# A change to a kernel

A Trainium2 kernel in raw Bass. Each change is traced through the code before it is run; then its result is given, and at the end why.

## The inputs

From the reference program:

~~~python
D_MODEL = 2048
BATCH = 1
SEQ = 256
DEPTH = 1
D_MIX = D_MODEL
D_POOL = D_MIX // 2
POOL_WINDOWS = (2, 4, 8, 16)
N_POOL_GROUPS = len(POOL_WINDOWS)
POOL_GROUP = D_POOL // N_POOL_GROUPS
D_ATTN = D_MIX - D_POOL
HEAD_DIM = 128
N_HEADS = D_ATTN // HEAD_DIM
IDX_HEADS = 16
IDX_DIM = 64
TOPK_MAX = 256
Q_BLOCK = 128
D_FF = 5632
CONV_WIDTH = 3
EPS = 1e-6
D_IN = D_POOL + 3 * D_ATTN + IDX_HEADS * IDX_DIM + IDX_DIM + IDX_HEADS
DEPTH_2 = 2
N_MIXERS = 2
N_FOX_LAYERS = (DEPTH_2 + 1) // 2
N_RET_LAYERS = DEPTH_2 // 2
FOX_HEAD_DIM = 128
FOX_HEADS = D_MODEL // FOX_HEAD_DIM
FOX_WIDTH = FOX_HEADS * FOX_HEAD_DIM
FOX_BLOCK = 128
FOX_IN_COLS = 4 * FOX_WIDTH + FOX_HEADS
RET_QK_DIM = 256
RET_HEADS = D_MODEL // RET_QK_DIM
RET_V_DIM = 2 * RET_QK_DIM
RET_QK_WIDTH = RET_HEADS * RET_QK_DIM
RET_V_WIDTH = RET_HEADS * RET_V_DIM
RET_CHUNK = 128
RET_IN_COLS = 2 * RET_QK_WIDTH + 2 * RET_V_WIDTH
ROPE_BASE = 10000.0
LN_EPS = 1e-5
GN_EPS = 1e-6
QK_EPS = 1e-6
def setup_inputs(seed=0):
    out = dict(first_inputs(seed))
    for name, value in second_inputs(seed + 1).items():
        if name != "x":
            out[name + "_2"] = value
    return out
def setup_inputs(seed=0):
    import zlib
    import numpy as np
    out = dict(_drawn_inputs(seed))
    spreads = {}
    factors = {'pool_scale': 4.675,
     'q_norm_g': 8.0,
     'k_norm_g': 8.0,
     'ffn_norm_g': 4.061,
     'conv_b': 8.0,
     'fox_b_f_2': 3.858,
     'fox_q_gain_2': 8.0,
     'fox_k_gain_2': 8.0}
    for name, (base, spread) in spreads.items():
        noise = np.random.default_rng([zlib.crc32(name.encode()), seed]).standard_normal(out[name].shape)
        drawn = base * np.exp(spread * noise) if base else spread * noise
        out[name] = jnp.asarray(drawn.astype(out[name].dtype))
    for name, factor in factors.items():
        out[name] = (out[name] * factor).astype(out[name].dtype)
    return out
~~~

## The kernel

This version passes the check below. Parts that the changes do not touch are left out, as marked.

~~~python
import numpy as np
import concourse.bass as bass
from concourse import mybir
from contextlib import ExitStack
F32 = mybir.dt.float32
F32R = mybir.dt.float32r
ALU = mybir.AluOpType
ACT = mybir.ActivationFunctionType
AX = mybir.AxisListType.X
P = 128
S = 256
TOK = S // P
D = 2048
KT = D // P
COL = 512
KC = 2
CH = KT // KC
NOUT = D // COL
# ... lines 19 to 38 left out
D_FF = 5632
PAIRS = D_FF // COL
# ... lines 41 to 44 left out
RET_PAIR = 2
RET_GROUPS = RET_HEADS // RET_PAIR
ALPHA = (2.0 * 2) ** 0.25
RAW = 4
# ... lines 49 to 55 stand in the diff
OUT_PARTS = ((0, 0, D // 2), (0, D // 2, D // 2), (1, 0, D // 2), (1, D // 2, COL), (1, 3 * COL, COL))
L1_CHUNKS = 16 + 2 + 16 + 24 + 16 + 24 + 8 + 8
L1_BLOCKS = 2 + 1 + 2 + 3 + 8 + 3 + 4 + 8
FFN_IN, FFN_OUT = 2 * CH, NOUT * 2
FOX_IN, FOX_OUT = 4 * CH, NOUT * 2
RET_IN, RET_OUT = 6 * CH, NOUT * 4
FFN_0 = L1_CHUNKS
FOX_0 = FFN_0 + PAIRS * (FFN_IN + FFN_OUT)
RET_0 = FOX_0 + 1 + FOX_GROUPS * (FOX_IN + FOX_OUT)
TOTAL = RET_0 + RET_GROUPS * (RET_IN + RET_OUT)
FFN_B = L1_BLOCKS
FOX_B = FFN_B + PAIRS * 6 + 4
RET_B = FOX_B + 1 + FOX_GROUPS * 8 + 4
class Count:
    def __init__(self, base, per=0, i=None):
        self.base, self.per, self.i = base, per, i
    def at(self, k=0, times=1):
        v = (self.base + k) * times
        return v if self.i is None else self.i * (self.per * times) + v
    def plus(self, k):
        return Count(self.base + k, self.per, self.i)
    def over(self, n):
        return Count(self.base // n, self.per // n, self.i)
    def some(self):
        return self.i is not None or self.base > 0
def constants():
# ... lines 82 to 86 left out
    for g, w in enumerate(POOL_W):
        for q in range(S):
            lo = max(q + 1 - w, 0)
# ... lines 90 to 107 left out
def mixers_kernel(nc, x, x_cols, w_in_narrow, fox_w_forget, w_in, pool_w, w_out, w_up, w_down, fox_w_in, fox_b_f, fox_w_out,
                  ret_w_in, ret_w_out, ln_gain, ln_bias, vectors, taps,
                  ident_d, causal_d, poolband_d, rotary_d, decay_d, out):
    ctx = ExitStack()
    with ctx:
        def sb(name, shape, dt=F32):
            return ctx.enter_context(nc.sbuf_tensor(name, shape, dt))
        def sem(name):
            return ctx.enter_context(nc.semaphore(name))
# ... lines 117 to 124 stand in the diff
        z = sb("z", [P, 6, TOK, COL])
        squares_out = z[:, 0:4, :, :].rearrange("p b t c -> p (b t c)").rearrange("p (t d) -> p t d", t=TOK)
        qk = sb("qk", [P, TOK, 8, HD])
        tmp = sb("tmp", [P, 4 * COL])
# ... lines 129 to 139 left out
        ident = sb("ident_sb", [P, P])
        causal = sb("causal_sb", [P, 3 * P])
        ones = sb("ones", [P, P])
        rot = sb("rot", [P, 2, TOK, P])
        cols = sb("cols", [P, 4, P])
# ... lines 145 to 152 left out
        rs = sb("rs", [P, TOK])
# ... lines 154 to 164 left out
        kwT, wT, diag, rbc = (spare[:, (2 + k) * S:(3 + k) * S] for k in range(4))
# ... lines 166 to 171 left out
        arena = sb("arena", [P, 6144])
        def part(at, *shape):
            n = int(np.prod(shape))
            names = "abc"[:len(shape)]
# ... lines 176 to 192 stand in the diff
        hi_done, lo_done = sem("hi_done"), sem("lo_done")
        used = sem("used")
        drained = [sem("drained0"), sem("drained1")]
        x_full, c_full = [sem(f"x_full{k}") for k in range(len(X_PARTS))], sem("c_full")
# ... lines 197 to 201 left out
        xt_mm, xt_hi, xt_lo = sem("xt_mm"), sem("xt_hi"), sem("xt_lo")
# ... lines 203 to 208 left out
        d_full, rbc_mm, rbc_sb, ki_part, ki_full, w_full = (sem(n) for n in (
# ... lines 210 to 220 left out
        want, got, added, pc = sem("power_want"), sem("power_got"), sem("power_added"), sem("power_const")
        W_RET = 4 + FOX_GROUPS + 1
        class Att:
            def __init__(self, p):
                self.normed = sem(p + "normed")
                self.gated = sem(p + "gated")
                self.tanh = sem(p + "tanh")
# ... lines 228 to 233 left out
                self.y_mm, self.y_hi, self.y_lo = sem(p + "y_mm"), sem(p + "y_hi"), sem(p + "y_lo")
        att, fox = Att("att_"), Att("fox_")
        r_rot, r_gated, r_tanh = sem("r_rot"), sem("r_gated"), sem("r_tanh")
        r_chain, r_rot_chain, fox_norm = sem("r_chain"), sem("r_rot_chain"), sem("fox_norm")
# ... lines 238 to 245 stand in the diff
        fox_in_v, fox_out_v = tiles(fox_w_in[0]), tiles(fox_w_out[0])
        ret_in_v, ret_out_v = tiles(ret_w_in[0]), tiles(ret_w_out[0])
        def block_out(eng, blk):
            eng.wait_ge(drained[blk.base % 2], blk.plus(2).over(2).at())
        def all_out(eng, blk):
            eng.wait_ge(drained[0], blk.plus(1).over(2).at())
            eng.wait_ge(drained[1], blk.over(2).at())
        def parts(g):
            j = g.base - (TOTAL - HELD)
            if g.i is None and 0 <= j < HELD - SPLIT:
# ... lines 256 to 261 stand in the diff
        @block.sync
        def _(sp):
            def chunk(g, src, kk=KC, n=COL):
                if g.base >= RAW or g.i is not None:
                    sp.wait_ge(lo_done, g.at(1 - RAW))
                slot = g.base % RAW
                sp.dma_start(raw[:, slot, 0:kk * n].rearrange("p (k c) -> p k c", k=kk), src)\
                    .then_inc(raw_full[slot], 16)
            def in_block(g, w_v, c0, n=COL, kk=KC, first=0):
                for c in range(first, KT // kk):
                    chunk(g.plus(c), w_v[:, c * kk:(c + 1) * kk, bass.ds(c0, n)], kk, n)
                return g.plus(KT // kk)
            def out_blocks(g, w_v, k0, kt):
                for n in range(NOUT):
                    for c in range(kt // KC):
                        chunk(g.plus(n * (kt // KC) + c),
                              w_v[:, bass.ds(k0 + c * KC, KC), n * COL:(n + 1) * COL])
                return g.plus(NOUT * kt // KC)
# ... lines 280 to 316 left out
            per = FFN_IN + FFN_OUT
# ... lines 318 to 328 left out
            per = FOX_IN + FOX_OUT
# ... lines 330 to 342 left out
            per = RET_IN + RET_OUT
# ... lines 344 to 356 left out
        def _(pool):
# ... lines 358 to 413 left out
            for t in range(TOK):
                pool.wait_ge(row_var, t + 1)
                var = row_stat[:, t, 2:3] if t == 0 else mv[:, 1, 1:2]
                nc.gpsimd.tensor_tensor(row_stat[:, t, 2:3], var, pconst[:, 1:2], ALU.add)\
                    .then_inc(row_eps, 1)
                pool.wait_ge(row_eps, t + 1)
                nc.gpsimd.tensor_tensor(row_stat[:, t, 3:4], row_stat[:, t, 2:3], pconst[:, 2:3], ALU.pow)\
                    .then_inc(row_pow, 1)
        @block.tensor
# ... lines 423 to 429 stand in the diff
                for k in range(kk):
                    if halves:
                        if g.base == 0 and k == 0:
                            pe.wait_ge(first_lo, 2)
                        elif g.base == 0:
                            pe.wait_ge(xt_lo, 1)
                            pe.wait_ge(lo_done, 1)
                        elif k == 0:
                            pe.wait_ge(lo_done, RET_0 + 1)
                            pe.wait_ge(ln_first_lo, 1)
                        else:
                            pe.wait_ge(xt_lo, 25)
                    wh = w_hi[:, slot, k * n:(k + 1) * n]
                    wl = w_lo[:, slot, k * n:(k + 1) * n]
# ... lines 444 to 450 stand in the diff
                done.then_inc(used, 1)
            def in_block(g, blk, step, slot, n=COL, kk=KC, build=None, hook=True):
                par = blk.base % 2
                if blk.plus(-1).some():
                    pe.wait_ge(drained[par], blk.over(2).at())
                for c in range(KT // kk):
                    halves = build in (0, 3) and c == 0
                    if build is not None and not halves:
                        pe.wait_ge(xt_lo, 8 * build + c + 1)
                    chunk(g.plus(c), par, x_hi, x_lo, c * kk, c == 0, c == KT // kk - 1, kk, n, halves)
                    ahead = 2 if build == 3 else 4
                    if build and c + ahead < 8:
                        xt(build, c + ahead)
                    step(slot + c)
            def out_slot(g, blk, y0, kt, s, y=(y_hi, y_lo)):
                per = kt // KC
                nb, c = s // per, s % per
                par = (blk.base + nb) % 2
                if c == 0:
                    pe.wait_ge(drained[par], blk.plus(nb).over(2).at())
                chunk(g.plus(s), par, *y, y0 + c * KC, c == 0, c == per - 1)
            def out_blocks(g, blk, y0, kt, step, slot, y=(y_hi, y_lo)):
                for s in range(NOUT * kt // KC):
                    out_slot(g, blk, y0, kt, s, y)
                    step(slot + s)
            def xt(phase, j):
# ... lines 477 to 496 left out
            def last_rows(g, blk, y0):
                par, slot = blk.base % 2, g.base % SPLIT
# ... lines 499 to 508 left out
            def last_out(g, blk, y0, phase):
                for s in range(NOUT):
                    if phase == 3 and s == NOUT - 1:
                        last_rows(g.plus(s), blk.plus(s), y0)
                        continue
                    out_slot(g, blk, y0, 2, s)
                    if phase < 3 and s >= 2:
                        xt(phase, 2 * s - 4)
                        xt(phase, 2 * s - 3)
            def narrow_block(g, blk, n, kk):
                par = blk.base % 2
                pe.wait_ge(drained[par], blk.over(2).at())
                o = acc[par][0][:, 0:S]
                for c in range(KT // kk):
                    pe.wait_ge(lo_done, g.at(c + 1))
                    slot = (g.base + c) % SPLIT
# ... lines 525 to 585 left out
                def step(s):
                    for h in range(GROUP):
                        if s - stride * h in ATT_AT:
                            att_step(A, ATT_AT[s - stride * h], n.plus(h), h, group, blk0)
# ... lines 590 to 612 left out
            def indexer(s):
# ... lines 614 to 631 left out
                elif s < 16:
                    for h in range(min(16, 2 * (s - 5)), min(16, 2 * (s - 5) + 2)):
# ... lines 634 to 638 left out
                        half = slice(64 * (h % 2), 64 * (h % 2) + 64)
# ... lines 640 to 645 left out
            def pool_step(s):
                if s < 8:
# ... lines 648 to 660 left out
                    mm(o[:, P:S], u[:, 1, :], band[:, c + S:c + 3 * P], False, True).then_inc(pd_mm, 1)
# ... lines 662 to 671 left out
            for b in range(3):
                in_block(Count(34 + 8 * b), Count(5 + b), pool_step, 8 * b)
            pe.wait_ge(py_lo, 8)
            out_blocks(Count(58), Count(8), 0, 4, none, 0)
            out_blocks(Count(66), Count(12), 4, 4, none, 0)
            step = att_slots(att, Count(0), Count(0), Count(8))
            for b in range(3):
                in_block(Count(74 + 8 * b), Count(16 + b), step, 8 * b)
# ... lines 680 to 720 stand in the diff
                    pe.wait_ge(xt_lo, 24)
                    for t in range(TOK):
                        done = nc.tensor.transpose(M[0][:, t * 16:(t + 1) * 16], cT[:, t * P:(t + 1) * P],
                                                   ident[0:FOX_HEADS, 0:FOX_HEADS])
                    done.then_inc(f_mm, 1)
            in_block(Count(FOX_0), Count(FOX_B), none, 0, build=2)
            forget_block(Count(FOX_0 + 8), Count(FOX_B + 1))
            for b in range(1, 4):
                in_block(Count(FOX_0 + 1 + 8 * b), Count(FOX_B + 1 + b), forget, 8 * b)
            per = FOX_IN + FOX_OUT
            def fox_group(i):
                last = i is None
# ... lines 733 to 739 left out
                pe.wait_ge(fox.y_lo, n.at(4))
# ... lines 741 to 786 left out
                def step(s):
                    for h in range(RET_PAIR):
                        if s - stride * h in RET_AT:
                            ret_step(RET_AT[s - stride * h], n.plus(h), h, group, blk0)
# ... lines 791 to 798 left out
            per = RET_IN + RET_OUT
# ... lines 800 to 846 left out
        def _(act):
            def a_(o, i_, f, **kw):
                return nc.scalar.activation(o, i_, f, **kw)
# ... lines 850 to 860 left out
            def drain(g, blk, zb, free=(), rms=False):
                act.wait_ge(used, g.at())
                for s, v in free:
                    act.wait_ge(s, v)
                par = blk.base % 2
                for t in range(TOK):
                    done = a_(z[:, zb, t, :], acc[par][t][:], ACT.Copy, **({"scale": rs[:, t:t + 1]} if rms else {}))
                done.then_inc(drained[par], 1)
# ... lines 869 to 927 left out
            def slots(g, n, step, s0=0):
                for s in range(s0, s0 + n):
                    split(g, s - s0 + LEAD)
                    step(s)
# ... lines 932 to 954 left out
                def step(s):
                    for h in range(GROUP):
                        m, r = n.plus(h), s - stride * h
                        if r in (0, 2, 3):
                            att_step(A, {0: "E", 2: "P", 3: "C"}[r], m, h, gq, gk)
                        elif r == 5:
                            act.wait_ge(A.y_mm, m.at(1))
                            a_(y_hi[:, y0 + h, :], M[3][:, 0:S], ACT.Copy, scale=half).then_inc(A.y_hi, 1)
# ... lines 963 to 1014 left out
            def pool_step(s):
                if s < 8:
                    act.wait_ge(pd_mm, s + 1)
                    a_(poolT[:, s, :], M[2 + s % 2][:, 0:S], ACT.Copy).then_inc(pd_sb, 1)
# ... lines 1019 to 1024 left out
            drain(Count(42), Count(5), 0, [(idx_mm, 4)], rms=True)
            slots(Count(42), 8, pool_step, 8)
            drain(Count(50), Count(6), 1, rms=True)
            slots(Count(50), 8, pool_step, 16)
            drain(Count(58), Count(7), 2, [(pd_mm, 8)], rms=True)
            slots(Count(58), 8, none)
            act.wait_ge(b_full, 16)
            slots(Count(66), 8, none)
            step = att_slots(att, Count(0), G_Q, G_K, 0, 1.0)
            slots(Count(74), 8, step)
            drain(Count(82), Count(16), 0, [(att.normed, 1)], rms=True)
            slots(Count(82), 8, step, 8)
            drain(Count(90), Count(17), 1, rms=True)
# ... lines 1038 to 1092 stand in the diff
            def forget(s):
                if s == 8:
                    act.wait_ge(used, FOX_0 + 9)
                    a_(fT[:, 3, :], acc[(FOX_B + 1) % 2][0][FORGET_LO:FORGET_LO + FOX_HEADS, 0:S], ACT.Copy)\
                        .then_inc(f_copied, 1)
                if s == 9:
                    block_out(act, Count(FOX_B + 1))
                    a_(fT[:, 1, :], fT[:, 0, :], ACT.Abs).then_inc(f_abs, 1)
                    act.wait_ge(f_abs, 1)
                    a_(fT[:, 1, :], fT[:, 1, :], ACT.Exp, scale=-1.0).then_inc(f_exp, 1)
                    act.wait_ge(f_exp, 1)
                    a_(fT[:, 2, :], fT[:, 1, :], ACT.Ln, bias=1.0).then_inc(f_log, 1)
            def tanh_gate(gated, zb, t_sem, n, blk):
                block_out(act, blk)
                if n.some():
                    act.wait_ge(gated, n.at())
# ... lines 1109 to 1115 left out
            per = FOX_IN + FOX_OUT
# ... lines 1117 to 1133 left out
            def ln_squares_of(nb):
                if nb == 0:
                    act.wait_ge(ln_shift, 1)
                for t in range(TOK):
# ... lines 1138 to 1141 left out
                    done = a_(z[:, (4, 5, 0, 1)[nb], t, :], res[:, t, nb * COL:(nb + 1) * COL], ACT.Square, scale=D ** -0.5,
                              bias=ln_stat[:, 0, t:t + 1], accum_out=ln_squares[:, t, nb:nb + 1])
# ... lines 1144 to 1180 left out
            per = RET_IN + RET_OUT
            def ret_group(i, tail):
# ... lines 1183 to 1185 left out
                free = {0: [(r_rot, i)], 2: [(r_o_mm, i * 2 - 1)], 3: [(r_o_mm, i * 2)], 4: [(r_t, i * 2)]}
# ... lines 1187 to 1197 left out
            a_(z[:, 0:2, :, :].rearrange("p b t c -> p (b t c)"), res[:, 0, :], ACT.Square, scale=D ** -0.5,
               bias=row_stat[:, 0, 1:2], accum_out=row_stat[:, 0, 2:3]).then_inc(row_var, 1)
        @block.vector
        def _(v):
            V = nc.vector
            def link(ins):
                dve_n[0] += 1
                ins.then_inc(dve, 1)
                v.wait_ge(dve, dve_n[0])
            class Chain:
                def __init__(self, s, n, per):
                    self.s, self.n, self.per, self.k = s, n, per, 0
                def link(self, ins):
                    self.k += 1
                    ins.then_inc(self.s, 1)
                    v.wait_ge(self.s, self.n.at(0, self.per) + self.k)
            def split(g, k):
# ... lines 1215 to 1218 left out
                a = g.base % SPLIT
                if g.i is None and g.base == FOX_0 + 8:
                    w = w_hi[:, a, :].rearrange("p (k c) -> p k c", c=FORGET_PAD)
                    r = raw[:, g.base % RAW, :].rearrange("p (k c) -> p k c", c=FORGET_PAD)
                    V.tensor_tensor(w[:, :, FORGET_LO:FORGET_LO + FOX_HEADS], r[:, :, 0:FOX_HEADS],
                                    w[:, :, 0:FOX_HEADS], ALU.subtract).then_inc(lo_done, 1)
# ... lines 1225 to 1231 stand in the diff
                v.wait_ge(drained[1 - par], blk.plus(1).over(2).at())
                for t in range(TOK):
                    c = slice(nb * COL, (nb + 1) * COL)
# ... lines 1235 to 1247 stand in the diff
                        if kt > KC:
# ... lines 1249 to 1255 stand in the diff
                    step(s0 + s)
            def xt_out(phase, j):
                v.wait_ge(xt_hi, 8 * phase + j + 1)
                xl = x_lo[:, 2 * j:2 * j + 2, :]
                xh = x_hi[:, 2 * j:2 * j + 2, :]
                if phase >= 2:
                    V.tensor_tensor(xl.rearrange("p k s -> p (k s)"), M[j % 4][:] if phase == 2 else tq[:, j % 2, :],
                                    xh.rearrange("p k s -> p (k s)"), ALU.subtract).then_inc(xt_lo, 1)
# ... lines 1264 to 1269 left out
                done.then_inc(xt_lo, 1)
# ... lines 1271 to 1290 left out
            def slots(g, n, step=lambda s: None, s0=0):
                for s in range(s0, s0 + n):
                    split(g, s - s0 + LEAD)
                    step(s)
# ... lines 1295 to 1330 left out
            def att_slots(A, n, y0, forget, head0, mask, stride=STRIDE):
                def one(h, r):
# ... lines 1333 to 1373 left out
                def step(s):
                    for h in range(GROUP):
                        one(h, s - stride * h)
# ... lines 1377 to 1490 left out
            def pool_step(s):
                topk(s)
                if 8 <= s < 16:
                    t = s - 8
                    v.wait_ge(py_hi, t + 1)
                    V.scalar_tensor_tensor(y_lo[:, t, :], M[t % 2][:, 0:S], gains[:, G_POOL + t:G_POOL + t + 1],
                                           y_hi[:, t, :], ALU.mult, ALU.subtract).then_inc(py_lo, 1)
            slots(Count(34), 24, pool_step)
            def norm_step(A, link, zr, s0, k, at=(0, 1, 3, 4)):
                def step(s):
                    if s - s0 in at:
                        norm_qk(A, link, at.index(s - s0), zr, k)
                return step
            def both(one, two):
                def step(s):
                    one(s)
                    two(s)
                return step
            out_slots(Count(58), Count(8), 4, norm_step(att, link, Count(6), 0, Count(1), (0, 2, 4, 6)))
            out_slots(Count(66), Count(12), 4)
            slots(Count(74), 24, both(att_slots(att, Count(0), 0, False, 0, pen),
                                      norm_step(att, link, Count(17), 18, Count(2))))
# ... lines 1513 to 1565 stand in the diff
            v.wait_ge(xt_mm, 16)
            for t in range(TOK):
                done = V.tensor_scalar(res[:, t, :], res[:, t, :], ALPHA, None, ALU.mult)
            link(done)
            slots(g.plus(8), 1)
            v.wait_ge(used, FOX_0 + 9)
            V.memset(fT[:, 4, :], 0.0)
            par = (FOX_B + 1) % 2
            v.wait_ge(f_copied, 1)
            V.scalar_tensor_tensor(fT[:, 0, :], acc[par][0][0:FOX_HEADS, 0:S], bfc[:, 0:1], fT[:, 3, :],
                                   ALU.add, ALU.add).then_inc(drained[par], 1)
            block_out(v, Count(FOX_B + 1))
            def forget(s):
                if s == 10:
                    v.wait_ge(f_log, 1)
                    link(V.scalar_tensor_tensor(fT[:, 3, :], fT[:, 0, :], 0.0, fT[:, 2, :], ALU.min, ALU.subtract))
                    V.tensor_tensor_scan(cT, fT[:, 3, :], fT[:, 4, :], 0.0, ALU.add, ALU.add).then_inc(c_ready, 1)
# ... lines 1583 to 1596 left out
            per = FOX_IN + FOX_OUT
# ... lines 1598 to 1823 left out
~~~

## The check

Each version is built for the chip and then run in the instruction-level simulator with its race detector on. The run must end, and the outputs must be finite and agree with the reference within bounds. A version can fail by a data race, a semaphore race, a deadlock, NaN or inf, wrong values, a read of memory that it has not written, or a refusal by the build. The simulator fills memory that was never written with NaN and refuses most reads of bytes that still belong to an earlier tile.

## Change 1, to the kernel above

~~~diff
--- before.py
+++ after.py
@@ -49,7 +49,6 @@
 SPLIT = 4
 LEAD = SPLIT - 1
 STRIDE, TAIL_STRIDE = 5, 2
-FFN_AT, FFN_TAIL_AT = (0, 2, 4, 6), (0, 2, 4, 7)
 TAIL = 3 * TAIL_STRIDE + 6
 HALF_AT = 8
 RET_STRIDE, RET_TAIL_STRIDE = 10, 8
@@ -117,8 +116,8 @@
         raw = sb("raw", [P, RAW, KC * COL])
         w_hi = sb("w_hi", [P, SPLIT, KC * COL], F32R)
         w_lo = sb("w_lo", [P, SPLIT, KC * COL], F32R)
-        x_hi = sb("x_hi", [P, KT, S], F32R)
-        x_lo = sb("x_lo", [P, KT, S], F32R)
+        x_both = sb("x_both", [P, 2, KT, S], F32R)
+        x_hi, x_lo = x_both[:, 0, :, :], x_both[:, 1, :, :]
         y_hi = sb("y_hi", [P, 8, S], F32R)
         y_lo = sb("y_lo", [P, 8, S], F32R)
         res = sb("res", [P, TOK, D])
@@ -176,17 +175,18 @@
             kw = dict(zip(names, shape))
             return arena[:, at:at + n].rearrange(f"p ({' '.join(names)}) -> p {' '.join(names)}", **kw)
         qiT, poolT, pw = part(0, 8, S), part(2048, 8, S), part(4096, 8, 256)
-        up = part(0, 2, 2, S + 2)
-        cg, cg2, cg3 = part(1032, 2, 2, S), part(2056, 2, 2, S), part(3080, 2, 2, S)
-        th, act_t, act_r = part(4104, 2, S), part(4616, 2, S), part(5128, 2, S)
+        up = [part(a * 4 * (S + 2), 4, S + 2) for a in range(2)]
+        conv = [part(2064 + a * 4 * S, 4, S) for a in range(2)]
+        th = part(4112, 4, S)
         gbc = part(0, 2, D)
         xT = part(0, KT, S)
         decay_rows = arena[:, 0:FOX_HEADS * S]
         c_dram = nc.dram_tensor("forget_sums", [FOX_HEADS, S], F32)
         rp = arena[:, 4096:6144]
-        acc = [[ctx.enter_context(nc.psum_tensor(f"acc{b}{t}", [P, COL], F32)) for t in range(TOK)]
-               for b in range(2)]
-        M = [ctx.enter_context(nc.psum_tensor(f"mix{b}", [P, COL], F32)) for b in range(4)]
+        acc_banks = ctx.enter_context(nc.psum_tensor("acc", [P, 4, COL], F32))
+        mix_banks = ctx.enter_context(nc.psum_tensor("mix", [P, 4, COL], F32))
+        acc = [[acc_banks[:, 2 * b + t, :] for t in range(TOK)] for b in range(2)]
+        M = [mix_banks[:, b, :] for b in range(4)]
         G_ATT, G_FFN, G_POOL, G_Q, G_K, G_FQ, G_FK, G_LG, G_LB = 0, 16, 32, 40, 41, 42, 43, 44, 60
         VECTORS = 76
         raw_full = [sem(f"raw_full{k}") for k in range(RAW)]
@@ -238,8 +238,11 @@
         dec_full, ln_full = sem("dec_full"), sem("ln_full")
         r_qk_mm, r_qk_sb, r_s_mm, r_st, r_o_mm = (sem("r_" + n) for n in ("qk_mm", "qk_sb", "s_mm", "st", "o_mm"))
         r_t, r_y, r_y_mm, r_hi, r_lo = (sem("r_" + n) for n in ("t", "y", "y_mm", "hi", "lo"))
-        u_mm, u_aff, u_c1, u_conv, u_tanh, u_r, u_act, u_hi, u_lo = (sem("u_" + n) for n in (
-            "mm", "aff", "c1", "conv", "tanh", "r", "act", "hi", "lo"))
+        u_copied, u_up, u_aff, u_c1, u_conv = ([sem(f"u_{n}{a}") for a in range(2)]
+                                               for n in ("copied", "up", "aff", "c1", "conv"))
+        u_tanh, u_r, u_act, u_hi, u_lo = (sem("u_" + n) for n in ("tanh", "r", "act", "hi", "lo"))
+        def flat(a):
+            return a.rearrange("p f s -> p (f s)")
         def tiles(w):
             return w.rearrange("(k p) c -> p k c", p=P)
         w_in_v, w_out_v, w_up_v, w_down_v = tiles(w_in), tiles(w_out), tiles(w_up), tiles(w_down)
@@ -256,6 +259,8 @@
                 hi, lo, k = (y_hi, y_lo, 4 * j) if j < 2 else (x_hi, x_lo, 4 * j)
                 return (a[:, k:k + 4, :].rearrange("p k s -> p (k s)") for a in (hi, lo))
             return w_hi[:, g.base % SPLIT, :], w_lo[:, g.base % SPLIT, :]
+        def ffn_banks(odd):
+            return (acc_banks, mix_banks) if odd else (mix_banks, acc_banks)
         def row_bank(nb):
             return acc[nb // 2][nb % 2][:]
         block = ctx.enter_context(nc.Block())
@@ -423,7 +428,7 @@
         def _(pe):
             def mm(o, l, r, start, stop):
                 return nc.tensor.matmul(o, l, r, start=start, stop=stop)
-            def chunk(g, b, lhs_hi, lhs_lo, k0, first, last, kk=KC, n=COL, halves=False):
+            def chunk(g, b, lhs_hi, lhs_lo, k0, first, last, kk=KC, n=COL, halves=False, banks=None):
                 if not halves:
                     pe.wait_ge(lo_done, g.at(1))
                 slot = g.base % SPLIT
@@ -444,7 +449,7 @@
                     for t in range(TOK):
                         xh = lhs_hi[:, k0 + k, t * P:(t + 1) * P]
                         xl = lhs_lo[:, k0 + k, t * P:(t + 1) * P]
-                        o = acc[b][t][:, 0:n]
+                        o = acc[b][t][:, 0:n] if banks is None else banks[:, 2 * b + t, :]
                         mm(o, xh, wh, first and k == 0, False)
                         mm(o, xh, wl, False, False)
                         done = mm(o, xl, wh, False, last and k == kk - 1)
@@ -680,41 +685,67 @@
             pe.wait_ge(att.y_lo, 4)
             step = att_slots(att, Count(4), Count(1), Count(19), TAIL_STRIDE)
             att_tail(Count(98), Count(19), 0, step, 4, (att.y_lo, 8), 1)
-            def ffn_slots(pair, blk0, starts=FFN_AT):
-                def step(s):
-                    if s in starts:
-                        f = starts.index(s)
-                        if f == 0:
-                            all_out(pe, blk0)
-                        for a in range(2):
-                            for t in range(TOK):
-                                c = a * S + t * P
-                                done = nc.tensor.transpose(M[f][:, c:c + P], z[:, a, t, f * P:(f + 1) * P], ident[:])
-                        done.then_inc(u_mm, 1)
-                return step
-            in_block(Count(FFN_0), Count(FFN_B), none, 0, build=1)
-            in_block(Count(FFN_0 + 8), Count(FFN_B + 1), none, 8)
+            def columns_block(g, free, banks, step, build=False):
+                for c in range(CH):
+                    if build:
+                        pe.wait_ge(xt_lo, 8 + c + 1)
+                    pe.wait_ge(lo_done, g.at(c + 1))
+                    slot = (g.base + c) % SPLIT
+                    for half in range(2):
+                        if c == 0:
+                            for blk in free[half]:
+                                block_out(pe, blk)
+                        for k in range(KC):
+                            kt = c * KC + k
+                            for f in (2 * half, 2 * half + 1):
+                                at = slice(k * COL + f * P, k * COL + (f + 1) * P)
+                                o = banks[:, f, :].rearrange("p (a s) -> p a s", a=2)
+                                if kt > 0:
+                                    mm(o[:, 0, :], w_lo[:, slot, at], x_hi[:, kt, :], False, False)
+                                done = mm(o, w_hi[:, slot, at], x_both[:, :, kt, :], kt == 0, kt == KT - 1)
+                                if kt == 0:
+                                    mm(o[:, 0, :], w_lo[:, slot, at], x_hi[:, kt, :], False, False)
+                    done.then_inc(used, 1)
+                    if build and c + 4 < 8:
+                        xt(1, c + 4)
+                    step(c)
+            def down(g, blk, y0, banks, kt):
+                per = kt // KC
+                for s in range(NOUT * per):
+                    nb, c = s // per, s % per
+                    if c == 0:
+                        block_out(pe, blk.plus(nb - 2 if nb >= 2 else -2))
+                    chunk(g.plus(s), nb % 2, y_hi, y_lo, y0 + c * KC, c == 0, c == per - 1, banks=banks)
+            def scales(s):
+                if s == 4:
+                    block_out(pe, Count(FFN_B))
+                    pe.wait_ge(d_full, 2)
+                    mm(acc[0][0][:, 0:S], ones[:], diag, True, True).then_inc(rbc_mm, 1)
+            B = Count(FFN_B)
+            columns_block(Count(FFN_0), [[B.plus(-2)], [B.plus(-1)]], acc_banks, none, True)
+            columns_block(Count(FFN_0 + 8), [[], []], mix_banks, scales)
             per = FFN_IN + FFN_OUT
-            def ffn_pair(i, last):
-                g = Count(FFN_0 + FFN_IN - per, per, i) if not last else Count(FOX_0 - 2 * FFN_OUT - FFN_IN)
-                blk = Count(FFN_B + 2 - 6, 6, i) if not last else Count(FOX_B - 14)
-                pair = Count(-1, 1, i) if not last else Count(PAIRS - 2)
-                step = ffn_slots(pair, blk)
-                in_block(g, blk, step, 0)
-                in_block(g.plus(8), blk.plus(1), step, 8)
-                pe.wait_ge(u_lo, pair.at(1, 4))
-                step = none
-                if last:
-                    step = ffn_slots(Count(PAIRS - 1), blk.plus(2), FFN_TAIL_AT)
-                out_blocks(g.plus(16), blk.plus(2), 0, 4, step, 0)
-                return step
-            with pe.Fori(1, PAIRS - 1) as i:
-                ffn_pair(i, False)
-            step = ffn_pair(None, True)
-            pe.wait_ge(u_lo, 4 * PAIRS - 2)
-            out_blocks(Count(FOX_0 - FFN_OUT), Count(FOX_B - 8), 4, 2, step, 8)
-            pe.wait_ge(u_lo, 4 * PAIRS)
-            last_out(Count(FOX_0 - 4), Count(FOX_B - 4), 6, 2)
+            def ffn_pair(g, blk, pair, odd, first=False):
+                gate_banks, value_banks = ffn_banks(odd)
+                if first:
+                    pe.wait_ge(rbc_sb, 2)
+                    columns_block(g, [[blk.plus(-2)], []], gate_banks, none)
+                    columns_block(g.plus(8), [[blk.plus(-1)], []], value_banks, none)
+                else:
+                    columns_block(g, [[blk.plus(-5)], []], gate_banks, none)
+                    columns_block(g.plus(8), [[blk.plus(-2)], [blk.plus(-1)]], value_banks, none)
+                pe.wait_ge(u_lo, pair)
+                down(g.plus(16), blk.plus(2), 0 if odd else 4, gate_banks, 4)
+            ffn_pair(Count(FFN_0 + FFN_IN), B.plus(2), 1, True, True)
+            with pe.Fori(2, PAIRS - 1, 2) as i:
+                for d in range(2):
+                    ffn_pair(Count(FFN_0 + FFN_IN + (d - 1) * per, per, i), Count(FFN_B + 2 + (d - 1) * 6, 6, i),
+                             Count(d, 1, i).at(), d == 1)
+            ffn_pair(Count(FOX_0 - 2 * FFN_OUT - FFN_IN), Count(FOX_B - 14), PAIRS - 1, False)
+            pe.wait_ge(u_lo, PAIRS)
+            down(Count(FOX_0 - FFN_OUT), Count(FOX_B - 8), 0, acc_banks, 2)
+            pe.wait_ge(u_lo, PAIRS + 1)
+            last_out(Count(FOX_0 - 4), Count(FOX_B - 4), 2, 2)
             def forget(s):
                 if s == 11:
                     pe.wait_ge(c_ready, 1)
@@ -1038,55 +1069,90 @@
             slots(Count(90), 8, step, 16)
             drain(Count(98), Count(18), 2, [(att.o_mm, 4)], rms=True)
             att_tail(Count(98), att_slots(att, Count(4), G_Q, G_K, 4, 1.0, TAIL_STRIDE))
-            def ffn_slots(pair, y0=0, starts=FFN_AT):
-                def tile(f):
-                    return Count(pair.base * 4 + f, pair.per * 4, pair.i)
-                def tap(a, f, j):
-                    c = pair.at(0, 4) + (a * D_FF // P + f)
-                    return cols[:, j, bass.ds(c, 1)]
-                def one(f, r):
-                    n, b = tile(f), f % 2
-                    if r == 0:
-                        act.wait_ge(u_mm, n.at(1))
-                        if f >= 2:
-                            act.wait_ge(u_act, n.at(-1))
-                        p2 = M[f][:].rearrange("p (a s) -> p a s", a=2)
-                        a_(up[:, b, :, 2:S + 2], p2, ACT.Copy)
-                        for a in range(2):
-                            done = a_(cg[:, b, a, :], M[f][:, a * S:(a + 1) * S], ACT.Identity,
-                                      scale=tap(a, f, 2), bias=tap(a, f, 3))
-                        done.then_inc(u_aff, 1)
-                    elif r == 1:
-                        act.wait_ge(u_conv, n.at(1))
-                        a_(th[:, b, :], cg3[:, b, 0, :], ACT.Tanh, scale=0.5).then_inc(u_tanh, 1)
-                    elif r == 2:
-                        act.wait_ge(u_act, n.at(1))
-                        a_(y_hi[:, y0 + f, :], act_t[:, b, :], ACT.Copy).then_inc(u_hi, 1)
+            def tap(pair, a, f, j):
+                c = pair.at(0, 4) + (a * D_FF // P + f)
+                return cols[:, j, bass.ds(c, 1)]
+            def copy_out(g, pair, a, banks):
+                act.wait_ge(used, g.at())
+                if pair.some():
+                    act.wait_ge(u_conv[a], pair.at(0, 2))
+                a_(up[a][:, :, 2:S + 2], banks[:, :, S:2 * S], ACT.Copy).then_inc(u_copied[a], 1)
+            def affine(pair, a, fs):
+                act.wait_ge(u_up[a], pair.at(1))
+                if pair.some():
+                    act.wait_ge(*((u_act, pair.at()) if a == 0 else (u_lo, pair.at())))
+                for f in fs:
+                    done = a_(conv[a][:, f, :], up[a][:, f, 2:S + 2], ACT.Identity, scale=tap(pair, a, f, 2),
+                              bias=tap(pair, a, f, 3))
+                    if f % 2 == 1:
+                        done.then_inc(u_aff[a], 1)
+            def tanh(pair):
+                act.wait_ge(u_conv[0], pair.at(0, 2) + 2)
+                a_(flat(th), flat(conv[0]), ACT.Tanh, scale=0.5).then_inc(u_tanh, 1)
+            def high(n, y0, f=0, nf=4):
+                act.wait_ge(u_act, n.at(1))
+                a_(flat(y_hi[:, y0 + f:y0 + f + nf, :]), flat(conv[1][:, f:f + nf, :]), ACT.Copy).then_inc(u_hi, 1)
+            def gate_part(pair, g, odd):
                 def step(s):
-                    for f in reversed(range(4)):
-                        one(f, s - starts[f])
+                    if s == 0:
+                        copy_out(g, pair, 0, ffn_banks(odd)[0])
+                    elif s in (1, 2):
+                        affine(pair, 0, (2 * s - 2, 2 * s - 1))
+                    elif s == 5:
+                        tanh(pair)
                 return step
+            def value_part(pair, g, odd):
+                def step(s):
+                    if s == 0:
+                        copy_out(g, pair, 1, ffn_banks(odd)[1])
+                    elif s in (1, 2):
+                        affine(pair, 1, (2 * s - 2, 2 * s - 1))
+                    elif s == 6:
+                        high(pair, 4 if odd else 0)
+                return step
+            def first_pair(s):
+                if s == 0:
+                    copy_out(Count(FFN_0 + 16), Count(0), 1, mix_banks)
+                elif s in (1, 2):
+                    affine(Count(0), s - 1, range(4))
+                elif s == 4:
+                    tanh(Count(0))
+                elif s == 7:
+                    high(Count(0), 0)
+            def last_value(s):
+                if s == 0:
+                    copy_out(Count(FOX_0 - 2 * FFN_OUT), Count(PAIRS - 1), 1, ffn_banks(False)[1])
+                elif s in (1, 2):
+                    affine(Count(PAIRS - 1), 1, (2 * s - 2, 2 * s - 1))
+                elif s in (4, 6):
+                    high(Count(PAIRS - 1 + (s - 4) // 2), 0, s - 4, 2)
+            def scales(s):
+                if s == 0:
+                    copy_out(Count(FFN_0 + 8), Count(0), 0, acc_banks)
+                elif s == 4:
+                    act.wait_ge(rbc_mm, 2)
+                    a_(rbc, acc[0][0][:, 0:S], ACT.Copy).then_inc(rbc_sb, 1)
             g = Count(FFN_0)
             first_block(1, g)
-            act.wait_ge(got, 4)
-            drain(g.plus(8), Count(FFN_B), 0, rms=True)
-            slots(g.plus(8), 8, none)
-            drain(g.plus(16), Count(FFN_B + 1), 1, rms=True)
+            slots(g.plus(8), 8, scales)
             per = FFN_IN + FFN_OUT
-            def ffn_pair(i, tail=none):
-                g = Count(FFN_0 + FFN_IN - per, per, i)
-                blk = Count(FFN_B + 2 - 6, 6, i)
-                step = ffn_slots(Count(-1, 1, i))
-                slots(g, 8, step)
-                drain(g.plus(8), blk, 0, [(u_mm, i * 4)], rms=True)
-                slots(g.plus(8), 8, step, 8)
-                drain(g.plus(16), blk.plus(1), 1, rms=True)
-                slots(g.plus(16), 8, tail)
-            with act.Fori(1, PAIRS - 1) as i:
-                ffn_pair(i)
-            step = ffn_slots(Count(PAIRS - 1), 4, FFN_TAIL_AT)
-            ffn_pair(PAIRS - 1, step)
-            slots(Count(FOX_0 - FFN_OUT), 8, step, 8)
+            pair = Count(1)
+            g = Count(FFN_0 + FFN_IN)
+            slots(g, 8, first_pair)
+            slots(g.plus(8), 8, gate_part(pair, g.plus(8), True))
+            slots(g.plus(16), 8, value_part(pair, g.plus(16), True))
+            with act.Fori(2, PAIRS - 1, 2) as i:
+                for d in range(2):
+                    g = Count(FFN_0 + FFN_IN + (d - 1) * per, per, i)
+                    slots(g, 8, none)
+                    slots(g.plus(8), 8, gate_part(Count(d, 1, i), g.plus(8), d == 1))
+                    slots(g.plus(16), 8, value_part(Count(d, 1, i), g.plus(16), d == 1))
+            pair = Count(PAIRS - 1)
+            g = Count(FOX_0 - 2 * FFN_OUT - FFN_IN)
+            slots(g, 8, none)
+            slots(g.plus(8), 8, gate_part(pair, g.plus(8), False))
+            slots(g.plus(16), 8, last_value)
+            slots(Count(FOX_0 - FFN_OUT), 8, none)
             g = Count(FOX_0)
             first_block(2, g)
             drain(g.plus(8), Count(FOX_B), 0)
@@ -1225,7 +1291,7 @@
                     return
                 hi, lo = parts(g)
                 V.tensor_tensor(lo, raw[:, g.base % RAW, :], hi, ALU.subtract).then_inc(lo_done, 1)
-            def add_out(g, blk, nb, sums_too=False):
+            def add_out(g, blk, nb, sums_too=False, banks=None):
                 par = blk.base % 2
                 v.wait_ge(used, g.at())
                 v.wait_ge(drained[par], blk.over(2).at())
@@ -1235,13 +1301,14 @@
                     if sums_too:
                         done = add_and_sum(t, nb, acc[par][t][:])
                     else:
-                        done = V.tensor_tensor(res[:, t, c], acc[par][t][:], res[:, t, c], ALU.add)
+                        done = V.tensor_tensor(res[:, t, c], acc[par][t] if banks is None else banks[:, 2 * par + t, :],
+                                               res[:, t, c], ALU.add)
                 done.then_inc(drained[par], 1)
             def add_and_sum(t, nb, o):
                 c = slice(nb * COL, (nb + 1) * COL)
                 return V.scalar_tensor_tensor(res[:, t, c], o, 1.0, res[:, t, c], ALU.mult, ALU.add,
                                               accum_out=ln_sums[:, t, nb:nb + 1])
-            def out_slots(g, blk, kt, step=lambda s: None, s0=0, after=lambda nb: None):
+            def out_slots(g, blk, kt, step=lambda s: None, s0=0, after=lambda nb: None, banks=None):
                 for nb in range(NOUT):
                     for c in range(kt // KC):
                         s = nb * (kt // KC) + c
@@ -1249,7 +1316,7 @@
                             split(g, s + LEAD)
                         if c < kt // KC - 1:
                             step(s0 + s)
-                    add_out(g.plus((nb + 1) * (kt // KC)), blk.plus(nb), nb)
+                    add_out(g.plus((nb + 1) * (kt // KC)), blk.plus(nb), nb, banks=banks)
                     if kt == KC:
                         split(g, s + LEAD)
                     after(nb)
@@ -1513,53 +1580,126 @@
             att_tail(Count(98), Count(19), att_slots(att, Count(4), 4, False, 0, pen, TAIL_STRIDE), 1)
             g = Count(FFN_0)
             first_block(1, g)
-            link(V.memset(up[:, :, :, 0:2], 0.0))
-            slots(g.plus(8), 8)
-            def ffn_slots(pair, y0=0, starts=FFN_AT):
-                def tile(f):
-                    return Count(pair.base * 4 + f, pair.per * 4, pair.i)
-                def tap(a, f, j):
-                    c = pair.at(0, 4) + (a * D_FF // P + f)
-                    return cols[:, j, bass.ds(c, 1)]
-                def one(f, r):
-                    n, b = tile(f), f % 2
-                    if r == 0:
-                        v.wait_ge(u_aff, n.at(1))
-                        for a in range(2):
-                            done = V.scalar_tensor_tensor(cg2[:, b, a, :], up[:, b, a, 1:S + 1], tap(a, f, 1),
-                                                          cg[:, b, a, :], ALU.mult, ALU.add)
-                        done.then_inc(u_c1, 1)
-                        v.wait_ge(u_c1, n.at(1))
-                        for a in range(2):
-                            done = V.scalar_tensor_tensor(cg3[:, b, a, :], up[:, b, a, 0:S], tap(a, f, 0),
-                                                          cg2[:, b, a, :], ALU.mult, ALU.add)
-                        done.then_inc(u_conv, 1)
-                    elif r == 1:
-                        v.wait_ge(u_tanh, n.at(1))
-                        if f >= 2:
-                            v.wait_ge(u_hi, n.at(-1))
-                        V.scalar_tensor_tensor(act_r[:, b, :], th[:, b, :], 1.0, cg3[:, b, 0, :], ALU.add, ALU.mult)\
-                            .then_inc(u_r, 1)
-                        v.wait_ge(u_r, n.at(1))
-                        V.scalar_tensor_tensor(act_t[:, b, :], act_r[:, b, :], 0.5, cg3[:, b, 1, :], ALU.mult, ALU.mult)\
-                            .then_inc(u_act, 1)
-                    elif r == 2:
-                        v.wait_ge(u_hi, n.at(1))
-                        V.tensor_tensor(y_lo[:, y0 + f, :], act_t[:, b, :], y_hi[:, y0 + f, :], ALU.subtract).then_inc(u_lo, 1)
+            for a in range(2):
+                done = V.memset(up[a][:, :, 0:2], 0.0)
+            link(done)
+            def tap(pair, a, f, j):
+                c = pair.at(0, 4) + (a * D_FF // P + f)
+                return cols[:, j, bass.ds(c, 1)]
+            def columns_out(blk, pair, a, banks):
+                v.wait_ge(u_copied[a], pair.at(1))
+                u = up[a][:, :, 2:S + 2]
+                V.tensor_tensor(u, banks[:, :, 0:S], u, ALU.add).then_inc(drained[blk.base % 2], 1)
+                block_out(v, blk)
+            def scale_rows(pair, a):
+                u = up[a][:, :, 2:S + 2]
+                V.tensor_tensor(u, u, rbc.rearrange("p (o s) -> p o s", o=1).to_broadcast([P, 4, S]), ALU.mult)\
+                    .then_inc(u_up[a], 1)
+            def taps_of(pair, a, half):
+                fs = (2 * half, 2 * half + 1)
+                v.wait_ge(u_aff[a], pair.at(0, 2) + half + 1)
+                for f in fs:
+                    done = V.scalar_tensor_tensor(conv[a][:, f, :], up[a][:, f, 1:S + 1], tap(pair, a, f, 1),
+                                                  conv[a][:, f, :], ALU.mult, ALU.add)
+                done.then_inc(u_c1[a], 1)
+                v.wait_ge(u_c1[a], pair.at(0, 2) + half + 1)
+                for f in fs:
+                    done = V.scalar_tensor_tensor(conv[a][:, f, :], up[a][:, f, 0:S], tap(pair, a, f, 0),
+                                                  conv[a][:, f, :], ALU.mult, ALU.add)
+                done.then_inc(u_conv[a], 1)
+            def gated(pair):
+                v.wait_ge(u_tanh, pair.at(1))
+                V.scalar_tensor_tensor(flat(th), flat(th), 1.0, flat(conv[0]), ALU.add, ALU.mult).then_inc(u_r, 1)
+            def product(pair, f=0, nf=4):
+                v.wait_ge(u_r, pair.at(1))
+                v.wait_ge(u_conv[1], pair.at(0, 2) + (f + nf) // 2)
+                c = flat(conv[1][:, f:f + nf, :])
+                V.scalar_tensor_tensor(c, flat(th[:, f:f + nf, :]), 0.5, c, ALU.mult, ALU.mult).then_inc(u_act, 1)
+            def low(n, y0, f=0, nf=4):
+                v.wait_ge(u_hi, n.at(1))
+                at = slice(y0 + f, y0 + f + nf)
+                V.tensor_tensor(flat(y_lo[:, at, :]), flat(conv[1][:, f:f + nf, :]), flat(y_hi[:, at, :]), ALU.subtract)\
+                    .then_inc(u_lo, 1)
+            def gate_part(pair, blk, odd):
                 def step(s):
-                    for f in reversed(range(4)):
-                        one(f, s - starts[f])
+                    if s == 0:
+                        columns_out(blk, pair, 0, ffn_banks(odd)[0])
+                        scale_rows(pair, 0)
+                    elif s in (2, 4):
+                        taps_of(pair, 0, s // 2 - 1)
+                    elif s == 6:
+                        gated(pair)
                 return step
+            def value_part(pair, blk, odd, y0):
+                def step(s):
+                    if s == 0:
+                        columns_out(blk, pair, 1, ffn_banks(odd)[1])
+                        scale_rows(pair, 1)
+                    elif s in (2, 4):
+                        taps_of(pair, 1, s // 2 - 1)
+                    elif s == 5:
+                        product(pair)
+                    elif s == 7:
+                        low(pair, y0)
+                return step
+            def last_value(pair, blk, odd):
+                def step(s):
+                    if s == 0:
+                        columns_out(blk, pair, 1, ffn_banks(odd)[1])
+                        scale_rows(pair, 1)
+                    elif s == 2:
+                        taps_of(pair, 1, 0)
+                    elif s == 3:
+                        product(pair, 0, 2)
+                    elif s == 4:
+                        taps_of(pair, 1, 1)
+                        low(pair, 0, 0, 2)
+                    elif s == 5:
+                        product(pair, 2, 2)
+                    elif s == 7:
+                        low(pair.plus(1), 0, 2, 2)
+                return step
+            def scales(s):
+                if s == 0:
+                    columns_out(Count(FFN_B), Count(0), 0, acc_banks)
+                elif s == 2:
+                    v.wait_ge(got, 4)
+                    for t in range(TOK):
+                        done = V.tensor_scalar(diag[:, t * P:(t + 1) * P], ident[:], rs[:, t:t + 1], None, ALU.mult)
+                    done.then_inc(d_full, 1)
+            def first_pair(s):
+                pair = Count(0)
+                if s == 0:
+                    columns_out(Count(FFN_B + 1), pair, 1, mix_banks)
+                    v.wait_ge(rbc_sb, 2)
+                    scale_rows(pair, 0)
+                elif s == 1:
+                    scale_rows(pair, 1)
+                elif s in (2, 3):
+                    taps_of(pair, 0, s - 2)
+                elif s in (4, 5):
+                    taps_of(pair, 1, s - 4)
+                    if s == 5:
+                        gated(pair)
+                elif s == 6:
+                    product(pair)
+                elif s == 7:
+                    low(pair, 0)
             per = FFN_IN + FFN_OUT
-            def ffn_pair(i, tail=lambda s: None):
-                g = Count(FFN_0 + FFN_IN - per, per, i)
-                slots(g, 16, ffn_slots(Count(-1, 1, i)))
-                out_slots(g.plus(16), Count(FFN_B + 4 - 6, 6, i), 4, tail)
-            with v.Fori(1, PAIRS - 1) as i:
-                ffn_pair(i)
-            step = ffn_slots(Count(PAIRS - 1), 4, FFN_TAIL_AT)
-            ffn_pair(PAIRS - 1, step)
-            out_slots(Count(FOX_0 - FFN_OUT), Count(FOX_B - 8), 2, step, 8)
+            slots(g.plus(8), 8, scales)
+            def ffn_pair(g, blk, pair, odd, step=lambda s: None, value=None):
+                slots(g, 8, step)
+                slots(g.plus(8), 8, gate_part(pair, blk, odd))
+                out_slots(g.plus(16), blk.plus(2), 4,
+                          value or value_part(pair, blk.plus(1), odd, 4 if odd else 0), banks=ffn_banks(odd)[0])
+            ffn_pair(Count(FFN_0 + FFN_IN), Count(FFN_B + 2), Count(1), True, first_pair)
+            with v.Fori(2, PAIRS - 1, 2) as i:
+                for d in range(2):
+                    ffn_pair(Count(FFN_0 + FFN_IN + (d - 1) * per, per, i), Count(FFN_B + 2 + (d - 1) * 6, 6, i),
+                             Count(d, 1, i), d == 1)
+            g, blk = Count(FOX_0 - 2 * FFN_OUT - FFN_IN), Count(FOX_B - 14)
+            ffn_pair(g, blk, Count(PAIRS - 1), False, value=last_value(Count(PAIRS - 1), blk.plus(1), False))
+            out_slots(Count(FOX_0 - FFN_OUT), Count(FOX_B - 8), 2)
             last_out(Count(FOX_0 - 4), Count(FOX_B - 4), 2)
             g = Count(FOX_0)
             first_block(2, g)
~~~

### Trace

**1. The diff, hunk by hunk.**
- FFN_AT and FFN_TAIL_AT are removed.
- `x_hi` and `x_lo` become views of `x_both` [P, 2, 16, 256].
- The arena is re-cut into `up[2]`, `conv[2]` and `th`.
- PSUM becomes `acc_banks` and `mix_banks`, each [P, 4, 512]. `acc[b][t]` is bank `2*b+t`.
- The `u_*` semaphores are redrawn.
- `ffn_banks(odd)` is added.
- PE `chunk` takes `banks`.
- PE FFN: `columns_block`, `down`, `scales` and `ffn_pair` replace the old block and transpose path.
- ACT FFN: copy, affine, tanh and high parts, with FFN drains removed.
- DVE: `add_out` and `out_slots` take `banks`.
- DVE FFN: `columns_out`, `scale_rows`, `taps_of`, `gated`, `product` and `low`.

**2. Constants.** CH = 16/2 = 8 and PAIRS = 11. FFN_0 = 16+2+16+24+16+24+8+8 = 114. FFN_B = 2+1+2+3+8+3+4+8 = 31, which is odd. Per pair there are 24 chunks and 6 blocks. FOX_0 = 114+264 = 378 and FOX_B = 31+66+4 = 101. Printed lines agree with the block numbering: chunk 34 goes with block 5, and chunk 98 with block 19.

**3. Arena.** `up` takes 2*4*258 = 2064 words, `conv` ends at 2064+2048 = 4112, and `th` ends at 5136, below 6144. The regions do not overlap. x_both is as large as the two former tensors together. PSUM holds 4+4 banks, exactly eight.

**4. Matmul shapes.** `mm(o, w_hi[...], x_both[:, :, kt, :], ...)` has 128 stationary columns and 2*256 = 512 moving columns, one bank. At kt = 0 the full-bank start precedes the w_lo product. The Trainium skill's PSUM page says a first matmul clears the whole bank's written bits. Later products accumulate, so columns 0:S hold hi·hi+lo·hi and S:2S hold hi·lo. The DVE adds the two halves. ACT first copies the second half and DVE reads only one PSUM input. These operands close.

**5. Loop indices.** `Fori(2, 10, 2)` gives i = 2, 4, 6, 8. For d = 0 the block base is 27: at i = 2 it is 39, the expected pair 2. For d = 1 it is 33: at i = 2 it is 45, pair 3. Chunk base 106 at i = 2 is 154, slot 2. The final pair 10 starts at block 101-14 = 87, which equals 33+54. The numbering closes.

**6. y halves.** An odd pair does the down product of the preceding even pair with y0 = 0, and `high`/`low` of an even pair write at 0. `pe.wait_ge(u_lo, pair)` is 1 for pair 1, met by pair 0's `low`. This agrees.

**7. Which PSUM banks does `down` write?** PE: `chunk(g.plus(s), nb % 2, y_hi, y_lo, ..., banks=banks)`, and `chunk` takes `banks[:, 2 * b + t, :]`. For pair 1, nb = 0 writes acc banks 0 and 1. nb = 1 writes banks 2 and 3, nb = 2 banks 0 and 1, nb = 3 banks 2 and 3.

**8. Which banks does DVE read for the same block?** `add_out(g..., blk.plus(nb), nb, banks=banks)` has `par = blk.base % 2` and reads `banks[:, 2 * par + t, :]`. For pair 1 the call passes `blk.plus(2)` = 33+2 = 35. At nb = 0, par = 1, so DVE reads banks 2 and 3. At nb = 1, block 36, it reads banks 0 and 1. The two engines disagree in every nb. Six blocks per pair preserve the parity: pair 2 uses block 41, pair 10 block 89, both odd.

**9. Is DVE's read of banks 2 and 3 ordered against PE's nb = 1 write?** For nb = 1 PE waits `block_out(pe, blk.plus(-2))`, the drain of gate block 33, which is passed long before. It does not wait for block 35. The chunk wait is `lo_done` for chunk g+2. With kt = 4, DVE splits up to g+4 before `add_out` of nb = 0, so that wait is also met earlier. The only PE increment that DVE waits for is `used` of nb = 0's last chunk. After that, DVE reads banks 2 and 3 while PE begins a start matmul there. Nothing orders the two. The Trainium skill's PSUM page calls a TensorE write and a VectorE read in one bank and quadrant at once a collision that the hardware does not arbitrate.

**10. Would the value be right otherwise?** No. Even a lucky schedule adds pair 1's old gate columns, or a partial nb = 1 product, to `res`.

**11. The entry to the FFN.** `columns_block(Count(FFN_0), [[B.plus(-2)], [B.plus(-1)]], acc_banks, ...)` has half 0 (banks 0, 1) wait for block 29. `last_out` goes through `out_slot`, with `par = (blk.base + nb) % 2`. Block 29 therefore sits in acc[1], banks 2 and 3, and block 30 in acc[0], banks 0 and 1. Half 0 starts on banks 0 and 1 without the drain of block 30; half 1 waits for block 30. Do the other waits cover it? `xt_lo` at 9 needs only the first tile pair of phase 1, and `lo_done` at 115 needs only chunk 114's split. The vector `last_out` body and the `xt` waits are left out, so this earlier exposure is likely rather than fully shown. It has the same parity error.

**12. The end of the FFN.** `down(Count(FOX_0 - FFN_OUT), Count(FOX_B - 8), 0, acc_banks, 2)` uses nb % 2 while DVE's `out_slots(..., Count(93), 2)` reads acc[93 % 2] = acc[1] at nb = 0. The same swap occurs. Its `last_out` at 97 writes acc[1] after block 95 drains, while block 96 was put by PE into the same banks.

**13. Deadlock and unwritten reads.** Every drained increment still comes once per block: `columns_out` for in-blocks and `add_out` for down-blocks, with counts independent of the banks chosen. The swapped banks were written by gate columns, so they are not unwritten memory. The printed lines show no cycle.

**14. Weighing.** The odd block base makes `nb % 2` and `blk.base % 2` opposite. The result is an unordered PE write and DVE read of one PSUM bank, certain at pair 1 and likely already at the FFN's first block. Wrong sums follow too, but the race detector should meet the unordered accesses first. The forecast is a data race.

Verdict before the run: it fails with a data race (chance of passing: 4 in 100).

### Result

The version failed with a data race.

~~~text
PsumBankConflict: PSUM bank conflict (core 0): DVE READ(acc) and the earlier PE WRITE(acc) both use PSUM bank 0, partitions 0-31, and nothing orders them: the earlier instruction is PE instruction #1620 and engine DVE is only synchronized with PE instructions through #1610.
Prior Instruction I-3633 :  PE Matmult out=[dt.float32@acc_set:[[2048, 128], [1, 256]]] in=[dt.float32r@x_both_set:[[8192, 128], [1, 256]], dt.float32r@w_lo_set+2048:[[4096, 128], [1, 128]]] start_tensor_calc=False stop_tensor_calc=False tile_size=(128, 128) tile_position=(0, 0) 
Current Instruction I-14499 : DVE TensorTensor wait:S[drained1]>=15 out=[dt.float32@res_set+1536:[[4096, 128], [1, 512]]] in=[dt.float32@acc_set:[[2048, 128], [1, 512]], dt.float32@res_set+1536:[[4096, 128], [1, 512]]] op=AluOpType.add 
~~~

## Trying a fix

Step 11 found this: PE #1620 (`w_lo_set+2048`, chunk 114) meets DVE's nb = 3 add of block 30 in bank 0. The entry waits need swapping. Steps 7, 8 and 12 show the same slip; `down` must follow block parity, with the later value-block waits swapped to match.

~~~diff
--- before.py
+++ after.py
@@ -716,5 +716,5 @@
                     if c == 0:
                         block_out(pe, blk.plus(nb - 2 if nb >= 2 else -2))
-                    chunk(g.plus(s), nb % 2, y_hi, y_lo, y0 + c * KC, c == 0, c == per - 1, banks=banks)
+                    chunk(g.plus(s), (blk.base + nb) % 2, y_hi, y_lo, y0 + c * KC, c == 0, c == per - 1, banks=banks)
             def scales(s):
                 if s == 4:
@@ -723,5 +723,5 @@
                     mm(acc[0][0][:, 0:S], ones[:], diag, True, True).then_inc(rbc_mm, 1)
             B = Count(FFN_B)
-            columns_block(Count(FFN_0), [[B.plus(-2)], [B.plus(-1)]], acc_banks, none, True)
+            columns_block(Count(FFN_0), [[B.plus(-1)], [B.plus(-2)]], acc_banks, none, True)
             columns_block(Count(FFN_0 + 8), [[], []], mix_banks, scales)
             per = FFN_IN + FFN_OUT
@@ -734,5 +734,5 @@
                 else:
                     columns_block(g, [[blk.plus(-5)], []], gate_banks, none)
-                    columns_block(g.plus(8), [[blk.plus(-2)], [blk.plus(-1)]], value_banks, none)
+                    columns_block(g.plus(8), [[blk.plus(-1)], [blk.plus(-2)]], value_banks, none)
                 pe.wait_ge(u_lo, pair)
                 down(g.plus(16), blk.plus(2), 0 if odd else 4, gate_banks, 4)
~~~

Block 30 is now drained before banks 0 and 1 restart. In every down product PE and DVE pick the same banks, and block 97 reuses those of block 95. Each swapped wait falls inside a chunk that already waited for both blocks, so no new cycle arises. The remaining risk is a second fault in left-out lines, such as `xt` or the reuse of the arena, so a pass is likely but not sure. Chance of passing: 82 in 100.

The patched version passed the check.

The run confirms that the three edits together cure the fault the check reported; no edit was tested alone, and the patched version was not run on a chip. The patch gives up the early start of half 0 at the entry, where it now waits for the newest block. Indexing `add_out` by `nb` instead would leave block 97 in the banks of block 96, whose drain PE does not await there.

## Why change 1 failed

The rule, from the message and the Trainium skill's PSUM page, is that a PE write and a DVE read of one bank and quadrant must be ordered. Before the change, `in_block` wrote block 31 into `acc[1]` after block 29's drain, so block 30 was safe in `acc[0]`. The page says the chip does not arbitrate; a start matmul could also overwrite unread sums. A chip is exposed to harm.

The trace in hindsight. The forecast was right. Step 11 decided it: it named the missing drain of block 30 and called the exposure likely because the vector `last_out` and `xt` waits are left out; the message settles that they do not order it. Steps 7 to 9 found the second fault, `nb % 2` against `blk.base % 2`, and step 12 carried it to the end. The run stopped earlier, so that race and step 10's wrong sums were not seen in a run; the patched version does not have the mismatch.

To carry over. When PSUM buffers chosen by block parity are re-cut into fixed banks, work out the parity of the first block at the entry. Then check that each bank's first new write is ordered, by its own wait or through another, after the drain of the block last held there, and that writer and reader compute the same bank.
